# A change to a kernel

A Trainium2 kernel in Tile. Each change is traced through the code before it is run; then its result is given, and at the end why.

## The inputs

From the reference program:

~~~python
D_MODEL = 2048
BATCH = 1
SEQ = 256
DEPTH = 2
GRID_W = 64
MIX_WIDTH = D_MODEL
HALF = MIX_WIDTH // 2
HEAD_DIM = 128
NA_HEADS = HALF // HEAD_DIM
NA_WIN_ROWS_MAX = 8
NA_WIN_COLS = 16
HG_HEADS = HALF // HEAD_DIM
HG_EXPAND = 128
HG_FDIM = HG_HEADS * HG_EXPAND
HG_VDIM = HALF // HG_HEADS
HG_CHUNK = 64
POOL_WINDOWS = (2, 4, 8, 16)
POOL_GROUPS = len(POOL_WINDOWS)
POOL_GROUP_DIM = HALF // POOL_GROUPS
GQA_Q_HEADS = HALF // HEAD_DIM
GQA_KV_HEADS = 2
KV_W = GQA_KV_HEADS * HEAD_DIM
Q_BLOCK = 128
ROPE_THETA = 10000.0
FFN_HIDDEN = -(-8 * D_MODEL // (3 * 256)) * 256
AB_IN = 3 * HALF + 2 * HG_FDIM + HG_FDIM + 2 * HALF
CD_IN = HALF + HALF + 2 * KV_W
N_AB = (DEPTH + 1) // 2
N_CD = DEPTH // 2
DN_ALPHA = (2 * DEPTH) ** 0.25
DN_BETA = (8 * DEPTH) ** -0.25
LN_EPS = 1e-5
RMS_EPS = 1e-6
kernel_name = "hybrid_natten_hgrn2_pool_gqa_encoder"
_drawn_inputs = setup_inputs
def setup_inputs(seed: int = 0) -> dict:
    key = jax.random.key(seed)
    ks = jax.random.split(key, 19)
    n = jax.random.normal
    f32 = jnp.float32
    return {
        "x": n(ks[0], (BATCH, SEQ, D_MODEL), f32),
        "ab_w_in": n(ks[1], (N_AB, D_MODEL, AB_IN), f32) * D_MODEL ** -0.5,
        "ab_w_out": n(ks[2], (N_AB, MIX_WIDTH, D_MODEL), f32) * (MIX_WIDTH ** -0.5 * DN_BETA),
        "na_rpb": 0.1 * n(ks[3], (N_AB, NA_HEADS, 2 * NA_WIN_ROWS_MAX - 1, 2 * NA_WIN_COLS - 1), f32),
        "hg_lb_logits": 0.5 * n(ks[4], (N_AB, HG_FDIM), f32),
        "hg_norm_w": 1.0 + 0.1 * n(ks[5], (N_AB, HALF), f32),
        "cd_w_in": n(ks[6], (N_CD, D_MODEL, CD_IN), f32) * D_MODEL ** -0.5,
        "cd_w_out": n(ks[7], (N_CD, MIX_WIDTH, D_MODEL), f32) * (MIX_WIDTH ** -0.5 * DN_BETA),
        "pool_w": n(ks[8], (N_CD, POOL_GROUPS, POOL_GROUP_DIM, POOL_GROUP_DIM), f32) * POOL_GROUP_DIM ** -0.5,
        "pool_scale": 1.0 + 0.1 * n(ks[9], (N_CD, HALF), f32),
        "d_q_norm": 1.0 + 0.1 * n(ks[10], (N_CD, HEAD_DIM), f32),
        "d_k_norm": 1.0 + 0.1 * n(ks[11], (N_CD, HEAD_DIM), f32),
        "ln_mix_g": 1.0 + 0.1 * n(ks[12], (DEPTH, D_MODEL), f32),
        "ln_mix_b": 0.02 * n(ks[13], (DEPTH, D_MODEL), f32),
        "ffn_w_gate": n(ks[14], (DEPTH, D_MODEL, FFN_HIDDEN), f32) * D_MODEL ** -0.5,
        "ffn_w_up": n(ks[15], (DEPTH, D_MODEL, FFN_HIDDEN), f32) * D_MODEL ** -0.5,
        "ffn_w_down": n(ks[16], (DEPTH, FFN_HIDDEN, D_MODEL), f32) * (FFN_HIDDEN ** -0.5 * DN_BETA),
        "ln_ffn_g": 1.0 + 0.1 * n(ks[17], (DEPTH, D_MODEL), f32),
        "ln_ffn_b": 0.02 * n(ks[18], (DEPTH, D_MODEL), f32),
    }
def setup_inputs(seed=0):
    import zlib
    import numpy as np
    out = dict(_drawn_inputs(seed))
    spreads = {}
    factors = {'na_rpb': 8.0, 'hg_norm_w': 3.546, 'd_q_norm': 8.0, 'd_k_norm': 8.0, 'pool_scale': 2.727}
    for name, (base, spread) in spreads.items():
        noise = np.random.default_rng([zlib.crc32(name.encode()), seed]).standard_normal(out[name].shape)
        drawn = base * np.exp(spread * noise) if base else spread * noise
        out[name] = __import__('jax').numpy.asarray(drawn.astype(out[name].dtype))
    for name, factor in factors.items():
        out[name] = (out[name] * factor).astype(out[name].dtype)
    return out
~~~

## The kernel

This version passes the check below. Parts that the changes do not touch are left out, as marked.

~~~python
import math
from contextlib import ExitStack
import numpy as np
import concourse.bass as bass
import concourse.tile as tile
from concourse import mybir
from concourse._compat import with_exitstack
from concourse.masks import make_identity
F32 = mybir.dt.float32
F32R = mybir.dt.float32r
I32 = mybir.dt.int32
AF = mybir.ActivationFunctionType
ALU = mybir.AluOpType
PSUM = bass.MemoryType.PSUM
P = 128
T = 256
NT = T // P
D = 2048
KT = D // P
NCH = 512
HEADS = 8
# ... lines 22 to 28 left out
ALPHA = 4.0 ** 0.25
# ... lines 30 to 33 left out
A_Q, A_K, A_V, H_Q, H_FF, H_FB, H_I, H_G = (8 * i for i in range(8))
def ab_plan():
    def chunk(kind, i):
        if kind in ("g", "v"):
            return [(H_G if kind == "g" else A_V) + 4 * i + a for a in range(4)]
        first, second = {"hgz": (H_FF, H_FB), "hgq": (H_Q, H_I), "qk": (A_Q, A_K)}[kind]
        return [first + 2 * i, first + 2 * i + 1, second + 2 * i, second + 2 * i + 1]
    return [((kind, i), chunk(kind, i)) for kind, i in AB_ORDER]
def cd_plan():
    return [
        ("kv", list(range(16, 20))),
        (("q", 0), list(range(8, 12))),
        (("q", 1), list(range(12, 16))),
        (("c", 0), list(range(0, 4))),
        (("c", 1), list(range(4, 8))),
    ]
AB_ORDER = (('hgz', 0), ('hgq', 0), ('hgz', 1), ('hgq', 1), ('g', 0), ('v', 0), ('qk', 0), ('qk', 1), ('hgz', 2), ('hgq', 2), ('hgz', 3), ('hgq', 3), ('v', 1), ('qk', 2), ('qk', 3), ('g', 1))
AB_OUT_GROUPS = (2, 0, 1, 3)
CD_OUT_GROUPS = (2, 0, 3, 1)
FIRST_STEP = 5
HELD = 6
# ... lines 55 to 63 stand in the diff
    mult, add, sub = ALU.mult, ALU.add, ALU.subtract
    cp = ctx.enter_context(tc.tile_pool(name="cp", bufs=1))
    wp = ctx.enter_context(tc.tile_pool(name="wp", bufs=1))
    ap_ = ctx.enter_context(tc.tile_pool(name="acts", bufs=1))
    sm = ctx.enter_context(tc.tile_pool(name="sm", bufs=4))
    banks = {}
    def open_banks(kind):
        if banks:
            banks["stack"].close()
        stack = ctx.enter_context(ExitStack())
        pool = stack.enter_context(tc.tile_pool(name="ps", bufs=1, space=PSUM, reuse_waits="tile"))
        banks.update(stack=stack, pool=pool, kind=kind)
    def bank(tag, bufs):
        return banks["pool"].tile([P, NCH], F32, tag=tag, name=tag, bufs=bufs)
    open_banks("uses")
    mhalf = cp.tile([P, 32], F32, name="mhalf")[:, :8]
    nc.gpsimd.memset(mhalf, -0.5)
    ident = cp.tile([P, P], F32, name="ident")
    make_identity(nc, ident)
    def acc():
        return bank("acc", 3 if banks["kind"] == "uses" else 4)
    def trp():
        return bank("tr", 2) if banks["kind"] == "uses" else bank("un", 4)
    def mxp():
        return bank("mx", 3)
    def transpose(o, src, eye):
        return nc.tensor.transpose(o, src, eye)
    def split(hi, lo, src):
        nc.scalar.copy(hi, src)
        return nc.vector.tensor_tensor(lo, src, hi.bitcast(F32), op=sub).ins
    pending = []
    rings = [(wp, 4)]
    turn = [0]
    def open_ring(pool, bufs):
        rings.append((pool, bufs))
        turn[0] = -12
# ... lines 100 to 106 stand in the diff
        held[0] -= 1
        slots = [r for r in rings for _ in range(r[1])]
        pool, bufs = rings[0] if turn[0] < 0 else slots[turn[0] * 3 % len(slots) if len(slots) % 3 else turn[0] % len(slots)]
        turn[0] += 1
        with tc.high_priority(offset=400):
            raw = wp.tile([P, 2, NCH], F32, tag="raw", name="raw", bufs=4)
            hi = pool.tile([P, 2, NCH], F32R, tag="whi", name="whi", bufs=bufs)
            lo = pool.tile([P, 2, NCH], F32R, tag="wlo", name="wlo", bufs=bufs)
            parts = 1 + len(between)
            n = 2 // parts
            for i in range(parts):
                if i:
                    between[i - 1]()
                s = slice(i * n, (i + 1) * n)
                load = nc.sync.dma_start(raw[:, s, :], src[:, s, :])
                if first[0]:
                    tc.keep_in_program_order(load)
                last_load[0] = load.ins
# ... lines 125 to 141 stand in the diff
        def step():
            if next(pending[0], None) is None:
                pending.pop()
        def mms(i, tok, pin=False, kks=(0, 1)):
            hi, lo = loaded[i]
            for kk in kks:
                xh, xl = lhs(tok, halves[i][1][kk])
                to = halves[i][2] if len(halves[i]) > 2 else 0
                same = [j for j in range(n) if len(halves[j]) < 3 or halves[j][2] == to]
                first = i == same[0] and kk == 0
                last = i == same[-1] and kk == 1
                o = outs[tok][to] if len(halves[i]) > 2 else outs[tok]
                mm3(o, (xh, xl), (hi[:, kk, :], lo[:, kk, :]), first and not seeded, last, pin, skip_group_check=seeded)
        if tok_major:
            for i, half in enumerate(halves):
                src = half[0]
                if pending and i >= FREE:
                    held[0] = 1
                loaded.append(load_half(src))
            for tok in range(NT):
                for i in range(n):
                    if pending and i >= FIRST_STEP:
                        step()
                    mms(i, tok, True)
                    if pending and tok == 0:
                        held[0] = HELD
                while pending:
                    step()
                if after:
                    after(tok)
        else:
            for i, half in enumerate(halves):
                src = half[0]
                loaded.append(load_half(src, before(i) if before else ()))
# ... lines 176 to 182 stand in the diff
    def rstd_of(var, n, scale=None, eps=LN_EPS):
        r = sm.tile([P, 8], F32, tag="rstd", name="rstd", bufs=6)
        if scale is None:
            nc.vector.tensor_scalar(r[:, :n], var, eps, None, op0=add)
        else:
            nc.vector.tensor_scalar(r[:, :n], var, scale, eps, op0=mult, op1=add)
        nc.gpsimd.tensor_tensor(r[:, :n], r[:, :n], mhalf[:, :n], op=ALU.pow)
        return r
    def new_xT():
        xh = [ap_.tile([P, KT, P], F32R, tag=f"xTh{t}", name=f"xTh{t}") for t in range(NT)]
        xl = [ap_.tile([P, KT, P], F32R, tag=f"xTl{t}", name=f"xTl{t}") for t in range(NT)]
        return xh, xl
    def new_yT():
        yh = ap_.tile([P, 4, T], F32R, tag="yTh", name="yTh", bufs=3)
        yl = ap_.tile([P, 4, T], F32R, tag="yTl", name="yTl", bufs=3)
        return yh, yl
    def fourth():
        return tuple(ap_.tile([P, 4, T], F32R, tag=n, name=n, bufs=1) for n in ("y4h", "y4l"))
    def x_lhs(xT):
        return lambda tok, k: (xT[0][tok][:, k, :], xT[1][tok][:, k, :])
    def y_lhs(groups):
        def f(tok, k):
            g = groups[k // 4]
            s = slice(tok * P, (tok + 1) * P)
            return g[0][:, k % 4, s], g[1][:, k % 4, s]
        return f
    def transpose4(src, hi, lo, ahead_by=0):
        t = trp()
        for k in range(4):
            transpose(t[:, k * P : (k + 1) * P], src[:, k * P : (k + 1) * P], ident)
        v = t.rearrange("p (k t) -> p k t", k=4)
        with tc.high_priority(offset=ahead_by):
            return split(hi, lo, v)
    def split_tile(pool, shape, src, tag, bufs=1):
        hi = pool.tile(shape, F32R, tag=tag + "h", name=tag + "h", bufs=bufs)
        lo = pool.tile(shape, F32R, tag=tag + "l", name=tag + "l", bufs=bufs)
        if src is not None:
            split(hi, lo, src)
        return hi, lo
    def mm3(o, lhs, rhs, start, stop, pin=False, **more):
        for n, (a, b) in enumerate(((1, 0), (0, 0), (0, 1))):
            ins = nc.tensor.matmul(o, lhs[a], rhs[b], start=start and n == 0, stop=stop and n == 2, **more)
            if pin:
                tc.keep_in_program_order(ins)
    def at(pair, *ix):
        return pair[0][ix], pair[1][ix]
    def new_stats():
        return [sm.tile([P, 4, 6], F32, tag=f"st{t}", name=f"st{t}", bufs=1) for t in range(NT)]
    def residual_tools(res, gam, bet, stats):
# ... lines 232 to 234 left out
        def evac(tok, n, psum, seeded, keep=False):
# ... lines 236 to 243 left out
        def norm(tok, xT=None, out_rows=None, late={}):
# ... lines 245 to 250 left out
            def centre(j):
                r, g, _ = cols(j)
                return nc.vector.scalar_tensor_tensor(r, late.get(j, r), mv[:, 0:1], g, op0=sub, op1=mult)
            def scale(j):
                r, _, b = cols(j)
# ... lines 256 to 258 left out
            if out_rows is None:
                for j in range(4):
                    centre(j)
                for j in range(4):
                    r, _, b = cols(j)
# ... lines 264 to 267 left out
            else:
                for j in (3, 0, 1):
                    tc.keep_in_program_order(centre(j))
                r, _, b = cols(3)
# ... lines 272 to 279 left out
        def flip(tok, xT):
            for j in range(4):
                s = slice(j * NCH, (j + 1) * NCH)
                r = res[tok][:, s]
                with tc.high_priority(offset=1000):
                    t = mxp() if j % 2 else trp()
                    for k in range(4):
                        tc.keep_in_program_order(transpose(t[:, k * P : (k + 1) * P], r[:, k * P : (k + 1) * P], ident))
                    hi, lo = (x[tok][:, 4 * j : 4 * j + 4, :] for x in xT)
                    v = t.rearrange("p (k t) -> p k t", k=4)
                    act = nc.scalar.copy(hi, v)
                    dve = nc.vector.tensor_tensor(lo, v, hi.bitcast(F32), op=sub)
                if j == 3:
                    ahead[:] = [dve.ins, act.ins]
                yield j
        return seed, evac, norm
    def load_gb(pool, i, which):
        g = pool.tile([P, D], F32, tag="gam", name="gam", bufs=1)
        b = pool.tile([P, D], F32, tag="bet", name="bet", bufs=1)
        nc.sync.dma_start(g, a[f"ln_{which}_g"][i : i + 1, :].to_broadcast([P, D]))
        nc.sync.dma_start(b, a[f"ln_{which}_b"][i : i + 1, :].to_broadcast([P, D]))
        return g, b
    def out_proj(w, order, groups, res, gb):
        seed, evac, norm = residual_tools(res, *gb, new_stats())
        lhs = y_lhs(groups)
        xT = new_xT()
        for n in range(4):
            outs = [acc() for _ in range(NT)]
            for tok in range(NT):
                if n == 3:
                    seed(tok, n, outs[tok], ALPHA)
            halves = [(w[n, 2 * g + i], two(4 * g + 2 * i)) for g in order for i in range(2)]
            def after(tok):
                with tc.high_priority(offset=1000 if n == 3 else 0):
                    evac(tok, n, outs[tok], n == 3, n == 3)
                    if n == 3:
# ... lines 316 to 496 stand in the diff
        open_ring(keep(f"er{layer}"), 4)
        open_ring(later_pool(stack, f"e{layer}"), 3)
        turn[0] = 0
        fp = later_pool(stack, f"g{layer}")
# ... lines 501 to 507 stand in the diff
            for j in range(2):
                evac(tok, j, outs[tok][j], True)
        outs = [[acc(), None] for _ in range(NT)]
        for tok in range(NT):
            outs[tok][1] = mxp()
        for j in range(2):
            for tok in range(NT):
                seed(tok, j, outs[tok][j], 1.0)
        def before(i):
            if i in (2, 3):
                flips.pop(0)()
            return ()
        mm_chunk(some((0, 1), [(ci, j, j) for ci in range(2) for j in range(2)]), yl, outs, after=both, before=before, seeded=True)
        if cdp:
            consts.append(cdp)
        ends = [[None, None, acc(), mxp()] for _ in range(NT)]
        for j in (2, 3):
            for tok in range(NT):
                seed(tok, j, ends[tok][j], 1.0)
        norms = []
        def after(tok):
            if tok == 0:
                with tc.issue_after(last_load[0]):
                    norms.append(residual_tools(res, *load_gb(fp, layer, "ffn"), stats)[2])
# ... lines 532 to 535 left out
        mm_chunk(some((2, 3), [(ci, j, j) for j in (2, 3) for ci in range(2)]), yl, ends, tok_major=True, after=after, seeded=True)
# ... lines 537 to 562 left out
    def ab_mixer(mp, xT, yT):
# ... lines 564 to 585 left out
        lg, ex, rs, lbp, lb, om = (sm.tile([P, HEADS], F32, name=n, bufs=1) for n in ("lg", "ex", "rs", "lbp", "lb", "om"))
# ... lines 587 to 599 left out
        lhs = x_lhs(xT)
        obn, hg, vn = {}, {}, {}
        def pair(tag, bufs=2):
            return mp.tile([P, 2, T], F32, tag=tag, name=tag, bufs=bufs)
        def nat(outs, scale=None):
# ... lines 605 to 635 left out
        def hgq(i, outs):
# ... lines 637 to 667 left out
            for l, m in enumerate(LEVELS + (P,)):
                def cut(x, which):
                    return x.rearrange("p h (b w m) -> p (h b) w m", w=2, m=m)[:, :, which, :]
                qq, kk = pair("qq"), pair("kk")
# ... lines 672 to 690 left out
            kk = pair("kk")
# ... lines 692 to 727 left out
        def gate(j, outs):
# ... lines 729 to 739 left out
        def natten(i, outs):
# ... lines 741 to 755 left out
            for h in range(2):
# ... lines 757 to 762 left out
                for qt in range(NT):
                    nc.vector.tensor_tensor_reduce(
# ... lines 765 to 767 left out
                        scale=1.0,
# ... lines 769 to 781 left out
        for c, ((kind, i), _) in enumerate(ab_plan()):
# ... lines 783 to 806 left out
            raw = wp.tile([P, 2, NT, T], F32, tag="raw", name="braw", bufs=4)
# ... lines 808 to 810 left out
    def cd_mixer(mp, consts, xT, yT):
        lhs = x_lhs(xT)
# ... lines 813 to 904 left out
        waiting = []
        for c, (kind, _) in enumerate(cd_plan()):
# ... lines 907 to 916 left out
            elif kind[0] == "q":
                for work in waiting:
# ... lines 919 to 922 left out
            else:
                pool(kind[1], outs)
                while waiting:
                    waiting.pop()()
    xT = new_xT()
    yT = [new_yT() for _ in range(3)] + [fourth()]
    with tc.tile_pool(name="wab", bufs=1) as wab:
        rings.append((wab, 2))
        with tc.tile_pool(name="ab", bufs=1) as mp:
            ab_mixer(mp, xT, yT)
    rings.pop()
    rp = ctx.enter_context(tc.tile_pool(name="res", bufs=1))
    res = [rp.tile([P, D], F32, name=f"res{t}") for t in range(NT)]
    for tok in range(NT):
        nc.sync.dma_start(res[tok], a["x"][tok * P : (tok + 1) * P, :])
    def later_pool(stack, name):
        return stack.enter_context(tc.tile_pool(name=name, bufs=1, reuse_waits="tile"))
# ... lines 940 to 943 left out
        stack = ExitStack()
# ... lines 945 to 950 left out
        xT = out_proj(w, groups, yT, res, load_gb(fp, i, "mix"))
        return ffn(i, xT, res, fp, close, keep, last)
    consts = []
    xT = layer_end(0, a["ab_out"], AB_OUT_GROUPS, yT, False)
    yT = [new_yT() for _ in range(3)] + [fourth()]
    with tc.tile_pool(name="cd", bufs=1, reuse_waits="tile") as mp:
# ... lines 957 to 971 left out
        lo, hi = np.clip(pos - w // 2, 0, T), np.clip(pos + w // 2, 0, T)
# ... lines 973 to 1053 left out
~~~

## The check

Each version is built for the chip and then run in the instruction-level simulator with its race detector on. The run must end, and the outputs must be finite and agree with the reference within bounds. A version can fail by a data race, a semaphore race, a deadlock, NaN or inf, wrong values, a read of memory that it has not written, or a refusal by the build. The simulator fills memory that was never written with NaN and refuses most reads of bytes that still belong to an earlier tile. Tile gives a tile its slot at its first write; tiles of one tag take their slots in the order in which the code first writes them, while other ready work may be reordered; a deadlock over slots is found when the kernel is built. The race detector takes semaphore waits and drains, with what follows from them, as order. Queue order serves between TensorE's matmuls and transposes, except in the row-tile case below; on another engine it does not order a compute instruction's write after an earlier compute instruction's read, whatever the distance. It also counts as data races, when nothing orders them, two engines on one PSUM bank and 32-partition quadrant, reads included; two matmuls from different row tiles of one tiling mode into one bank and quadrant; and two Pool instructions in which different Q7 cores both read or both write the same 16 partitions, the cores being counted from each operand's start partition. A wait on an engine's compute instruction covers its earlier compute instructions. Most reads of SBUF or PSUM bytes last written under another tensor's name are refused, padding included.

## Change 1, to the kernel above

~~~diff
--- before.py
+++ after.py
@@ -55,9 +55,115 @@
 FREE = 7
 ROUNDS = (((2, 3), (0, 1)), ((4, 5), (2, 3)), ((6, 7), (4, 5)), ((8, 9), (6, 7)), ((10,), (8,)))
 LAST = (9, 10)
-SEVEN = (3, 4, 5, 6, 7)
-GAPS = (1, 1, 1, 1, 2)
-ORDER = (3, 0, 4, 5, 1, 6, 7, 2)
+SEVEN = (2, 3, 4, 5, 6, 7)
+HALF = "ppssspsssp"
+class Place:
+    def __init__(self, make, old, before):
+        self.make, self.old, self.before, self.tile, self.users = make, old, before, None, []
+    def get(self):
+        if self.tile is None:
+            self.tile = self.make()
+        return self.tile
+class Plan:
+    COST = {"PE": {512: 227, 128: 90}, "DVE": {1024: 1140, 512: 610, 256: 350}, "ACT": {1024: 980, 512: 560}}
+    def __init__(self, tc):
+        self.tc, self.ops, self.rings, self.wrote, self.read = tc, [], {}, {}, {}
+    def place(self, tag, bufs, make):
+        ring = self.rings.setdefault(tag, [])
+        ring.append(Place(make, ring[-bufs] if len(ring) >= bufs else None, ring[-1] if ring else None))
+        return ring[-1]
+    def op(self, engine, size, fn, reads=(), writes=(), times=1, lag=0, due=0):
+        cost = 50 if engine == "SP" else self.COST[engine][size] * times
+        i = len(self.ops)
+        needs = {}
+        for x in reads:
+            if x in self.wrote:
+                needs[self.wrote[x]] = 1
+            self.read.setdefault(x, []).append(i)
+        for x in writes:
+            if x in self.wrote:
+                needs[self.wrote[x]] = 1
+            for r in self.read.pop(x, ()):
+                needs.setdefault(r, 0)
+            self.wrote[x] = i
+        for place, _ in (*reads, *writes):
+            if isinstance(place, Place) and i not in place.users:
+                place.users.append(i)
+        needs.pop(i, None)
+        first = [p for p, _ in writes if isinstance(p, Place)]
+        self.ops.append((engine, cost, size, fn, needs, first, lag))
+        return i
+    def run(self):
+        ops = self.ops
+        n = len(ops)
+        needs = [dict(o[4]) for o in ops]
+        for i, o in enumerate(ops):
+            for p in o[5]:
+                if p.old:
+                    for u in p.old.users:
+                        needs[i].setdefault(u, 0)
+                if p.before:
+                    needs[i].setdefault(p.before.users[0], 0)
+            needs[i].pop(i, None)
+        users = [[] for _ in ops]
+        for i in range(n):
+            for j in needs[i]:
+                users[j].append(i)
+        order, left, queue = [], [len(x) for x in needs], [i for i in range(n) if not needs[i]]
+        while queue:
+            i = queue.pop()
+            order.append(i)
+            for j in users[i]:
+                left[j] -= 1
+                if not left[j]:
+                    queue.append(j)
+        assert len(order) == n
+        due, t = [1e12] * n, 0
+        pe = [i for i in range(n) if ops[i][0] == "PE"]
+        for i in pe:
+            due[i], t = t, t + ops[i][1]
+        for i in reversed(order):
+            own = 4500 if ops[i][0] == "SP" else ops[i][1]
+            for j in users[i]:
+                due[i] = min(due[i], due[j] - own - (ops[i][6] + 100 if ops[j][0] != ops[i][0] else 0))
+        ready, left = [0.0] * n, [len(x) for x in needs]
+        free = dict.fromkeys(("PE", "ACT", "DVE", "SP"), 0.0)
+        open_ = {e: {i for i in range(n) if ops[i][0] == e and not left[i]} for e in free}
+        queue, at, start, bus = 0, 0.0, [0.0] * n, 0.0
+        for _ in range(n):
+            best = None
+            for e in free:
+                if e == "PE":
+                    picks = [pe[queue]] if queue < len(pe) and not left[pe[queue]] else []
+                else:
+                    picks = open_[e]
+                if picks:
+                    t = max(free[e], min(ready[i] for i in picks))
+                    c = min((t, due[i], i) for i in picks if ready[i] <= t)
+                    best = c if best is None else min(best, c)
+            t, _, i = best
+            e, cost, _, _, _, _, lag = ops[i]
+            open_[e].discard(i)
+            queue += e == "PE"
+            start[i], free[e] = t, t + cost
+            end = t + cost
+            if e == "SP":
+                bus = max(t + 1600, bus) + ops[i][2] / 360 * 1000
+                end = bus + 300
+            for j in users[i]:
+                x = end if needs[j][i] else t + cost
+                ready[j] = max(ready[j], x + (100 + lag * needs[j][i] if ops[j][0] != e else 0))
+                left[j] -= 1
+                if not left[j]:
+                    open_[ops[j][0]].add(j)
+        self.start = start
+        seen = set()
+        for i in sorted(range(n), key=lambda i: (start[i], i)):
+            with self.tc.high_priority(offset=400):
+                for ins in ops[i][3]():
+                    if ops[i][0] in seen:
+                        self.tc.keep_in_program_order(ins)
+                    seen.add(ops[i][0])
 @with_exitstack
 def trunk(ctx: ExitStack, tc: tile.TileContext, a, out):
     nc = tc.nc
@@ -100,7 +206,6 @@
     ahead = []
     held = [0]
     last_load = [None]
-    low = []
     first = [True]
     def load_half(src, between=()):
         behind = ahead if held[0] > 0 else ()
@@ -125,17 +230,10 @@
                 with ExitStack() as order:
                     for ins in behind:
                         order.enter_context(tc.issue_after(ins))
-                    low.append(split(hi[:, s, :], lo[:, s, :], raw[:, s, :]))
+                    split(hi[:, s, :], lo[:, s, :], raw[:, s, :])
         return hi, lo
     def two(k):
         return k, k + 1
-    later = []
-    def half_done(n=1):
-        for entry in list(later):
-            entry[0] -= n
-            if entry[0] <= 0:
-                later.remove(entry)
-                entry[1]()
     def mm_chunk(halves, lhs, outs, tok_major=False, after=None, before=None, seeded=False):
         n = len(halves)
         loaded = []
@@ -176,7 +274,6 @@
                 for kks in ((0,), (1,)) if before and i == 0 else ((0, 1),):
                     for tok in range(NT):
                         mms(i, tok, kks=kks)
-                half_done()
             if after:
                 for tok in range(NT):
                     after(tok)
@@ -316,181 +413,304 @@
                         norm(tok, xT, late={3: outs[tok]})
             mm_chunk(halves, lhs, outs, tok_major=(n == 3), after=after, seeded=(n == 3))
         return xT
-    def forms_of(sp, xT, out, seven, tag):
-        n = len(seven)
-        xs = sp.tile([P, NT, 2 * n, P], F32, tag="rs", name="xs", bufs=2)
-        fs = sp.tile([P, 4, n, P], F32, tag="z", name="fs", bufs=2)
-        yield
-        for t in range(NT):
-            s = slice(2 * seven[0], 2 * seven[0] + 2 * n)
-            nc.vector.tensor_tensor(xs[:, t], xT[0][t][:, s, :].bitcast(F32), xT[1][t][:, s, :].bitcast(F32), op=add)
-            yield
-        x11, x12, x21, x22 = (xs[:, t, e : 2 * n : 2, :] for t in range(2) for e in range(2))
-        e, f, g, h = (fs[:, i] for i in range(4))
-        nc.vector.tensor_tensor(e, x22, x21, op=sub)
-        nc.vector.tensor_tensor(f, e, x11, op=add)
-        yield
-        nc.vector.tensor_tensor(g, x11, x21, op=sub)
-        nc.vector.tensor_tensor(h, x12, f, op=sub)
-        yield
-        hi, lo = split_tile(sp, [P, 4, n, P], fs, tag)
-        for i, p in enumerate(seven):
-            x = lambda t, k: (xT[0][t][:, k, :], xT[1][t][:, k, :])
-            e, f, g, h = (at((hi, lo), slice(None), j, i) for j in range(4))
-            out[p] = {"11": x(0, 2 * p), "12": x(0, 2 * p + 1), "22": x(1, 2 * p + 1), "e": e, "f": f, "g": g, "h": h}
-    def load_seven(sp, src, room):
-        with tc.high_priority(offset=400):
-            raw = sp.tile([P, 4, NCH], F32, tag="rs", name="rs", bufs=2)
-            hi = sp.tile([P, 4, NCH], F32R, tag="sh", name="sh", bufs=2)
-            lo = sp.tile([P, 4, NCH], F32R, tag="sl", name="sl", bufs=2)
-            z = sp.tile([P, 2, NCH], F32, tag="z", name="z", bufs=2)
-            last_load[0] = nc.sync.dma_start(raw, src).ins
-            nc.vector.tensor_tensor(z, raw[:, 0:3:2], raw[:, 3:4].to_broadcast([P, 2, NCH]), op=add)
-            nc.vector.tensor_tensor(raw[:, 2], z[:, 0], raw[:, 2], op=add)
-            split(hi[:, :2], lo[:, :2], raw[:, 0:3:2])
-            split(hi[:, 2:], lo[:, 2:], z)
-            nc.vector.tensor_tensor(room, raw[:, 2], raw[:, 1], op=add)
-        return lambda i: (hi[:, i, :], lo[:, i, :]), room
     BEGIN = ((0, "11", "c11"), (1, "f", "c12"), (2, "e", "c22"), (3, "g", "c21"))
-    def unit(sp, w, lhs, forms, y, down, flips):
-        def run(n):
-            for _ in range(n):
-                next(down, None)
-        run(1)
-        for _ in range(NT):
-            flips.pop(0)()
-        run(1)
-        b = {n: bank("un", 4) for n in ("c11", "c12", "c22", "c21")}
-        edge, room = {}, None
-        for i, (p, gap) in enumerate(zip(SEVEN, GAPS)):
-            if i % 2:
-                room = ap_.tile([P, 4, T], F32R, tag=("y4h", "y4l")[i // 2], name="ze4", bufs=1)
-                room = room.rearrange("p (e a) t -> p e (a t)", e=2).bitcast(F32)
-            own = room[:, (i + 1) % 2] if i else sp.tile([P, NCH], F32, tag="ze", name="ze", bufs=1)
-            wt, edge[p] = load_seven(sp, w[p], own)
-            for j, x, name in BEGIN:
-                mm3(b[name], forms[p][x], wt(j), i == 0, i == len(SEVEN) - 1, True)
-            if i == len(SEVEN) - 1:
-                with tc.high_priority(offset=1000):
-                    g0, g1 = (sp.tile([P, NCH], F32, tag=n, name=n, bufs=1) for n in ("g0", "g1"))
-                    nc.scalar.copy(g0, b["c11"])
-                    nc.vector.tensor_tensor(g1, b["c12"], g0, op=sub)
-                    nc.vector.tensor_tensor(b["c12"], g1, b["c22"], op=sub)
-                    nc.vector.tensor_tensor(g1, g1, b["c21"], op=sub)
-                    nc.scalar.activation(b["c21"], g1, AF.Copy, scale=-1.0)
-                    nc.vector.tensor_tensor(b["c22"], g1, b["c22"], op=sub)
-            run(gap)
-        left = {n: 2 * (8 - len(SEVEN)) + (n != "c22") * len(SEVEN) for n in b}
-        def product(name, x, wt):
-            left[name] -= 1
-            mm3(b[name], x, wt, False, left[name] == 0, True, skip_group_check=True)
-        for p in ORDER:
-            if p in SEVEN:
-                hi, lo = load_half(w[p][:, 1:3])
-                for i, x, name in ((0, "12", "c11"), (1, "h", "c12")):
-                    product(name, forms[p][x], (hi[:, i, :], lo[:, i, :]))
-                with tc.high_priority(offset=400):
-                    ends = split_tile(sp, [P, NCH], edge[p], "zf", 2)
-                product("c21", forms[p]["22"], ends)
-                half_done()
-                continue
-            for n, ks in ((0, (2 * p, 2 * p + 1)), (1, (2 * p + 1, 2 * p))):
-                hi, lo = load_half(w[p][:, 2 * n : 2 * n + 2])
+    def inner(layer, sp, xT, y4, res):
+        plan = Plan(tc)
+        w, wd = a[f"gu{layer}"], a[f"down{layer}"]
+        lhs = x_lhs(xT)
+        forms, flips = {}, []
+        def tile_of(pool, shape, tag, bufs, dtype=F32):
+            return plan.place(tag, bufs, lambda: pool.tile(shape, dtype, tag=tag, name=tag, bufs=bufs))
+        def of_bank(tag):
+            return plan.place(tag, 4, lambda: bank(tag, 4))
+        def parts(hi, lo, src, size, high, low, reads, at=0):
+            plan.op("ACT", size, lambda: [nc.scalar.copy(high(), src())], reads, [(hi, at)])
+            plan.op(
+                "DVE",
+                size,
+                lambda: [nc.vector.tensor_tensor(low(), src(), high().bitcast(F32), op=sub)],
+                [*reads, (hi, at)],
+                [(lo, at)],
+            )
+        def load(place, src, size):
+            plan.op("SP", size, lambda: [nc.sync.dma_start(place.get(), src)], (), [(place, 0)])
+        def piece(src):
+            raw = tile_of(wp, [P, 2, NCH], "raw", 4)
+            hi, lo = (tile_of(wp, [P, 2, NCH], n, 4, F32R) for n in ("whi", "wlo"))
+            load(raw, src, 524)
+            parts(hi, lo, raw.get, 1024, hi.get, lo.get, [(raw, 0)])
+            return lambda j: ((hi, 0), (lo, 0), lambda: (hi.get()[:, j, :], lo.get()[:, j, :]))
+        def product(o, x, wt, begin, end, more=(), **kw):
+            hi, lo, get = wt
+            xs = x if callable(x) else lambda: x
+            def fn():
+                x, r = xs(), get()
+                for n, (i, j) in enumerate(((1, 0), (0, 0), (0, 1))):
+                    yield nc.tensor.matmul(o.get(), x[i], r[j], start=begin and n == 0, stop=end and n == 2, **kw)
+            plan.op("PE", NCH, fn, [hi, lo, *more], [(o, 0)], 3, 250)
+        def make_forms(n, seven):
+            k = len(seven)
+            xs, fs = tile_of(sp, [P, NT, 2 * k, P], "rs", 2), tile_of(sp, [P, 4, k, P], "z", 1)
+            hi, lo = (tile_of(sp, [P, 4, k, P], f"f{n}{e}", 1, F32R) for e in "hl")
+            s = slice(2 * seven[0], 2 * seven[0] + 2 * k)
+            for t in range(NT):
+                plan.op(
+                    "DVE",
+                    k * 256,
+                    lambda t=t: [
+                        nc.vector.tensor_tensor(
+                            xs.get()[:, t], xT[0][t][:, s, :].bitcast(F32), xT[1][t][:, s, :].bitcast(F32), op=add
+                        )
+                    ],
+                    (),
+                    [(xs, t)],
+                )
+            both = [(xs, 0), (xs, 1)]
+            x = lambda t, e: xs.get()[:, t, e : 2 * k : 2, :]
+            f = lambda i: fs.get()[:, i]
+            for i, l, r, op, on in (
+                (0, lambda: x(1, 1), lambda: x(1, 0), sub, ()),
+                (1, lambda: f(0), lambda: x(0, 0), add, (0,)),
+                (2, lambda: x(0, 0), lambda: x(1, 0), sub, ()),
+                (3, lambda: x(0, 1), lambda: f(1), sub, (1,)),
+            ):
+                plan.op(
+                    "DVE",
+                    256,
+                    lambda i=i, l=l, r=r, op=op: [nc.vector.tensor_tensor(f(i), l(), r(), op=op)],
+                    [*both, *((fs, j) for j in on)],
+                    [(fs, i)],
+                )
+            parts(hi, lo, fs.get, k * 512, hi.get, lo.get, [(fs, i) for i in range(4)])
+            for i, p in enumerate(seven):
+                own = [(hi, 0), (lo, 0)]
+                forms[p] = {
+                    "11": (lhs(0, 2 * p), ()),
+                    "12": (lhs(0, 2 * p + 1), ()),
+                    "22": (lhs(1, 2 * p + 1), ()),
+                    **{
+                        m: (lambda j=j, i=i: (hi.get()[:, j, i], lo.get()[:, j, i]), own)
+                        for j, m in enumerate("efgh")
+                    },
+                }
+        views = [v.rearrange("p (e a) t -> p e (a t)", e=2).bitcast(F32)[:, e] for v in y4 for e in range(2)]
+        def edge_place(i):
+            if 1 <= i <= 4:
+                return plan.place(f"ze{i}", 1, lambda: views[i - 1])
+            return tile_of(sp, [P, NCH], f"ze{i}", 1)
+        def load_seven(src, i):
+            raw = tile_of(sp, [P, 4, NCH], "rs", 2)
+            z = tile_of(sp, [P, 2, NCH], "z", 1)
+            hi, lo = (tile_of(sp, [P, 4, NCH], n, 2, F32R) for n in ("sh", "sl"))
+            ze = edge_place(i)
+            load(raw, src, 1049)
+            r, g = raw.get, z.get
+            tt = nc.vector.tensor_tensor
+            plan.op(
+                "DVE",
+                1024,
+                lambda: [tt(g(), r()[:, 0:3:2], r()[:, 3:4].to_broadcast([P, 2, NCH]), op=add)],
+                [(raw, 0)],
+                [(z, 0)],
+            )
+            plan.op("DVE", 512, lambda: [tt(r()[:, 2], g()[:, 0], r()[:, 2], op=add)], [(z, 0), (raw, 0)], [(raw, 1)])
+            for n, src, reads in ((0, lambda: r()[:, 0:3:2], [(raw, 0), (raw, 1)]), (1, g, [(z, 0)])):
+                h, l = ((lambda x=x, n=n: x.get()[:, 2 * n : 2 * n + 2]) for x in (hi, lo))
+                parts(hi, lo, src, 1024, h, l, reads, n)
+            plan.op("DVE", 512, lambda: [tt(ze.get(), r()[:, 2], r()[:, 1], op=add)], [(raw, 0), (raw, 1)], [(ze, 0)])
+            return lambda j: ((hi, j // 2), (lo, j // 2), lambda: (hi.get()[:, j], lo.get()[:, j])), ze
+        def flip():
+            g, gread, y, tok = flips.pop(0)
+            t = of_bank("un")
+            s = slice(tok * P, (tok + 1) * P)
+            plan.op(
+                "PE",
+                P,
+                lambda: (transpose(t.get()[:, k * P : (k + 1) * P], g()[:, k * P : (k + 1) * P], ident) for k in range(4)),
+                [gread],
+                [(t, 0)],
+                4,
+                250,
+            )
+            v = lambda: t.get().rearrange("p (k t) -> p k t", k=4)
+            plan.op("ACT", 512, lambda: [nc.scalar.copy(y.get()[0][:, :, s], v())], [(t, 0)], [(y, ("h", tok))])
+            plan.op(
+                "DVE",
+                512,
+                lambda: [nc.vector.tensor_tensor(y.get()[1][:, :, s], v(), y.get()[0][:, :, s].bitcast(F32), op=sub)],
+                [(t, 0), (y, ("h", tok))],
+                [(y, ("l", tok))],
+            )
+        def gated(tok, gate, up, y):
+            g = tile_of(sp, [P, NCH], f"g{tok}", 1)
+            plan.op("ACT", 512, lambda: [nc.scalar.activation(g.get(), gate.get(), AF.Silu)], [(gate, 0)], [(g, 0)])
+            plan.op(
+                "DVE",
+                512,
+                lambda: [nc.vector.tensor_tensor(g.get(), g.get(), up.get(), op=mult)],
+                [(g, 0), (up, 0)],
+                [(g, 0)],
+            )
+            flips.append((g.get, (g, 0), y, tok))
+        def new_y():
+            return plan.place("y", 3, new_yT)
+        def whole(c, y):
+            gate, up = [], []
+            for i in range(8):
+                wt = piece(w[c, i][:, :2])
+                if not i:
+                    gate = [of_bank("acc") for _ in range(NT)]
                 for tok in range(NT):
                     for kk in range(2):
-                        product(f"c{tok + 1}{n + 1}", lhs(tok, ks[kk]), (hi[:, kk, :], lo[:, kk, :]))
-                half_done()
-        with tc.high_priority(offset=1000):
-            for tok in range(NT):
-                g = sp.tile([P, NCH], F32, tag=f"g{tok}", name=f"g{tok}", bufs=1)
-                nc.scalar.activation(g, b[f"c{tok + 1}1"], AF.Silu)
-                nc.vector.tensor_tensor(g, g, b[f"c{tok + 1}2"], op=mult)
-                s = slice(tok * P, (tok + 1) * P)
-                flips.append(lambda g=g, s=s: transpose4(g, y[0][:, :, s], y[1][:, :, s], 1000))
-    def down_steps(w, chunks, ys, res, start):
-        lhs = y_lhs(ys)
-        step = len(chunks)
-        for first in range(0, 4, step):
-            ns = range(first, first + step)
-            outs = {n: [acc() for _ in range(NT)] for n in ns}
-            r = {n: [res[tok][:, n * NCH : (n + 1) * NCH] for tok in range(NT)] for n in ns}
-            fresh = start and first == 0
-            if not fresh:
-                with tc.high_priority(offset=400):
+                        product(gate[tok], lhs(tok, 2 * i + kk), wt(kk), (i, kk) == (0, 0), (i, kk) == (7, 1))
+                if i == 3:
+                    for _ in range(NT):
+                        flip()
+            for i in range(8):
+                wt = piece(w[c, i][:, 2:])
+                if not i:
+                    up = [of_bank("un") for _ in range(NT)]
+                for tok in range(NT):
+                    for kk in range(2):
+                        product(up[tok], lhs(tok, 2 * i + 1 - kk), wt(kk), (i, kk) == (0, 0), (i, kk) == (7, 1))
+            for tok in range(NT):
+                gated(tok, gate[tok], up[tok], y)
+        def unit(w, y, down):
+            run = lambda: next(down, None)
+            run()
+            for _ in range(NT):
+                flip()
+            run()
+            b = {n: of_bank("un") for n in ("c11", "c12", "c22", "c21")}
+            edge = {}
+            for i, p in enumerate(SEVEN):
+                wt, edge[p] = load_seven(w[p], i)
+                for j, x, name in BEGIN:
+                    v, more = forms[p][x]
+                    product(b[name], v, wt(j), i == 0, i == len(SEVEN) - 1, more)
+                if i == len(SEVEN) - 1:
+                    g0, g1 = (tile_of(sp, [P, NCH], n, 1) for n in ("g0", "g1"))
+                    o = {n: (lambda n=n: b[n].get()) for n in b}
+                    tt = nc.vector.tensor_tensor
+                    def minus(to, toget, x, xget, y, yget):
+                        plan.op(
+                            "DVE", 512, lambda: [tt(toget(), xget(), yget(), op=sub)], [(x, 0), (y, 0)], [(to, 0)], 1, 50
+                        )
+                    plan.op("ACT", 512, lambda: [nc.scalar.copy(g0.get(), o["c11"]())], [(b["c11"], 0)], [(g0, 0)])
+                    minus(g1, g1.get, b["c12"], o["c12"], g0, g0.get)
+                    minus(b["c12"], o["c12"], g1, g1.get, b["c22"], o["c22"])
+                    minus(g1, g1.get, g1, g1.get, b["c21"], o["c21"])
+                    plan.op(
+                        "ACT",
+                        512,
+                        lambda: [nc.scalar.activation(o["c21"](), g1.get(), AF.Copy, scale=-1.0)],
+                        [(g1, 0)],
+                        [(b["c21"], 0)],
+                        1,
+                        50,
+                    )
+                    minus(b["c22"], o["c22"], g1, g1.get, b["c22"], o["c22"])
+                run()
+            left = {n: 2 * (8 - len(SEVEN)) + (n != "c22") * len(SEVEN) for n in b}
+            def more(name, x, wt):
+                left[name] -= 1
+                v, reads = x
+                product(b[name], v, wt, False, left[name] == 0, reads, skip_group_check=True)
+            plain = [(p, n) for p in range(8) if p not in SEVEN for n in range(2)]
+            seven = list(SEVEN)
+            for kind in HALF:
+                if kind == "s":
+                    p = seven.pop(0)
+                    wt = piece(w[p][:, 1:3])
+                    more("c11", forms[p]["12"], wt(0))
+                    more("c12", forms[p]["h"], wt(1))
+                    hi, lo = (tile_of(sp, [P, NCH], n, 2, F32R) for n in ("zfh", "zfl"))
+                    parts(hi, lo, edge[p].get, 512, hi.get, lo.get, [(edge[p], 0)])
+                    more("c21", forms[p]["22"], ((hi, 0), (lo, 0), lambda hi=hi, lo=lo: (hi.get(), lo.get())))
+                    continue
+                p, n = plain.pop(0)
+                wt = piece(w[p][:, 2 * n : 2 * n + 2])
+                ks = (2 * p + n, 2 * p + 1 - n)
+                for tok in range(NT):
+                    for kk in range(2):
+                        more(f"c{tok + 1}{n + 1}", (lhs(tok, ks[kk]), ()), wt(kk))
+            for tok in range(NT):
+                gated(tok, b[f"c{tok + 1}1"], b[f"c{tok + 1}2"], y)
+        def down_steps(chunks, ys, start):
+            step = len(chunks)
+            for first in range(0, 4, step):
+                ns = range(first, first + step)
+                outs = {n: [of_bank("acc") for _ in range(NT)] for n in ns}
+                r = {n: [res[tok][:, n * NCH : (n + 1) * NCH] for tok in range(NT)] for n in ns}
+                fresh = start and first == 0
+                for n in ns:
+                    for tok in range(NT):
+                        if not fresh:
+                            o, v, key = outs[n][tok], r[n][tok], (f"res{tok}", n)
+                            fn = lambda o=o, v=v: [
+                                nc.scalar.activation(o.get(), v, AF.Copy, scale=ALPHA if start else 1.0)
+                            ]
+                            plan.op("ACT", 512, fn, [key], [(o, 0)], 1, 50)
+                for ci, c in enumerate(chunks):
                     for n in ns:
-                        for tok in range(NT):
-                            nc.scalar.activation(outs[n][tok], r[n][tok], AF.Copy, scale=ALPHA if start else 1.0)
-            for ci, c in enumerate(chunks):
-                for n in ns:
-                    for i in range(2):
-                        hi, lo = load_half(w[n, 2 * c + i])
-                        for tok in range(NT):
-                            for kk in range(2):
-                                begin = (ci, i, kk) == (0, 0, 0)
-                                end = (ci, i, kk) == (step - 1, 1, 1)
-                                x = lhs(tok, 4 * ci + 2 * i + kk)
-                                mm3(outs[n][tok], x, (hi[:, kk, :], lo[:, kk, :]), fresh and begin, end, True, skip_group_check=not fresh)
-                        half_done()
-                        if (ci, i) == (step - 1, 1):
+                        for i in range(2):
+                            wt = piece(wd[n, 2 * c + i])
                             for tok in range(NT):
-                                if fresh:
-                                    nc.vector.scalar_tensor_tensor(r[n][tok], r[n][tok], ALPHA, outs[n][tok], op0=mult, op1=add)
-                                else:
-                                    nc.scalar.copy(r[n][tok], outs[n][tok])
-                        yield
+                                for kk in range(2):
+                                    begin = (ci, i, kk) == (0, 0, 0)
+                                    end = (ci, i, kk) == (step - 1, 1, 1)
+                                    s, y, k = slice(tok * P, (tok + 1) * P), ys[ci], 2 * i + kk
+                                    x = lambda y=y, k=k, s=s: tuple(e[:, k, s] for e in y.get())
+                                    more = [(y, (e, tok)) for e in "hl"]
+                                    product(outs[n][tok], x, wt(kk), fresh and begin, end, more, skip_group_check=not fresh)
+                            if (ci, i) == (step - 1, 1):
+                                for tok in range(NT):
+                                    o, v, key = outs[n][tok], r[n][tok], (f"res{tok}", n)
+                                    if fresh:
+                                        fn = lambda o=o, v=v: [
+                                            nc.vector.scalar_tensor_tensor(v, v, ALPHA, o.get(), op0=mult, op1=add)
+                                        ]
+                                    else:
+                                        fn = lambda o=o, v=v: [nc.scalar.copy(v, o.get())]
+                                    plan.op("DVE" if fresh else "ACT", 512, fn, [(o, 0), key], [key])
+                            yield
+        for n in range(len(SEVEN) // 2):
+            make_forms(n, SEVEN[2 * n : 2 * n + 2])
+        ys = {0: new_y()}
+        for tok in range(NT):
+            z = edge_place(1 + tok)
+            flips.append((z.get, (z, 0), ys[0], tok))
+        y = new_y()
+        whole(1, y)
+        ys[1] = y
+        for units, chunks in ROUNDS:
+            down = down_steps(chunks, [ys[c] for c in chunks], chunks[0] == 0)
+            for c in units:
+                ys[c] = new_y()
+                unit(w[c], ys[c], down)
+            assert next(down, None) is None
+        plan.run()
+        groups = [ys[c].get() for c in LAST]
+        return groups, [lambda g=g, y=y, t=t: transpose4(g(), *(e[:, :, t * P : (t + 1) * P] for e in y.get()), 1000) for g, _, y, t in flips]
     def ffn(layer, xT, res, mix_pool, close_mix, keep, last):
         lhs = x_lhs(xT)
         w = a[f"gu{layer}"]
-        def whole(c, first):
-            gouts = [acc() for _ in range(NT)]
-            sil = {}
-            def silu(tok):
-                if sps:
-                    sil[tok] = sps[0].tile([P, NCH], F32, tag=f"g{tok}", name=f"g{tok}", bufs=1)
-                else:
-                    sil[tok] = mix_pool.tile([P, NCH], F32, tag="sil", name="sil", bufs=3)
-                nc.scalar.activation(sil[tok], gouts[tok], AF.Silu)
-            mm_chunk([(w[c, i][:, :2], (2 * i, 2 * i + 1)) for i in range(8)], lhs, gouts, tok_major=first, after=silu)
-            uouts = [mxp() for _ in range(NT)]
-            y = new_yT()
-            def gated(tok):
-                with tc.high_priority(offset=1000):
-                    nc.vector.tensor_tensor(sil[tok], sil[tok], uouts[tok], op=mult)
-                s = slice(tok * P, (tok + 1) * P)
-                work = lambda: transpose4(sil[tok], y[0][:, :, s], y[1][:, :, s], 0 if first else 1000)
-                if first:
-                    later.append([4 + tok, work])
-                else:
-                    flips.append(work)
-            mm_chunk([(w[c, i][:, 2:], (2 * i + 1, 2 * i)) for i in range(8)], lhs, uouts, after=gated)
-            return y
+        y4 = fourth()
+        sil = y4[0].rearrange("p (e a) t -> p e (a t)", e=2).bitcast(F32)
+        gouts = [acc() for _ in range(NT)]
+        def silu(tok):
+            nc.scalar.activation(sil[:, tok], gouts[tok], AF.Silu)
+        mm_chunk([(w[0, i][:, :2], (2 * i, 2 * i + 1)) for i in range(8)], lhs, gouts, tok_major=True, after=silu)
+        uouts = [mxp() for _ in range(NT)]
+        def gated(tok):
+            with tc.high_priority(offset=1000):
+                nc.vector.tensor_tensor(sil[:, tok], sil[:, tok], uouts[tok], op=mult)
+        mm_chunk([(w[0, i][:, 2:], (2 * i + 1, 2 * i)) for i in range(8)], lhs, uouts, after=gated)
+        close_mix()
         stack = ExitStack()
-        forms, making, sps, flips = {}, [], [], []
-        def make():
-            with tc.issue_after(low[-1]):
-                for _ in range(2):
-                    if next(making[0], "end") == "end":
-                        making.pop(0)
-                        if not making:
-                            return
-            later.append([1, make])
-        def change_rooms():
-            close_mix()
-            sps.append(later_pool(stack, f"sp{layer}"))
-            for n, e in enumerate((2, 4, 5)):
-                making.append(forms_of(sps[0], xT, forms, SEVEN[2 * n : e], f"f{n}"))
-            later.append([1, make])
-        groups = {c: None for c in range(2)}
-        groups[0] = whole(0, True)
-        later.append([6, change_rooms])
-        groups[1] = whole(1, False)
         open_banks("units")
+        groups, flips = inner(layer, later_pool(stack, f"sp{layer}"), xT, y4, res)
         wd = a[f"down{layer}"]
-        for units, chunks in ROUNDS:
-            down = down_steps(wd, chunks, [groups[c] for c in chunks], res, chunks[0] == 0)
-            for c in units:
-                groups[c] = new_yT()
-                unit(sps[0], w[c], lhs, forms, groups[c], down, flips)
         stack.close()
         open_banks("uses")
         cdp = None if last else keep("cdc")
@@ -501,7 +721,7 @@
         nxt = None if last else new_xT()
         stats = new_stats()
         seed, evac, _ = residual_tools(res, None, None, stats)
-        yl = y_lhs([groups[c] for c in LAST])
+        yl = y_lhs(groups)
         def some(ns, order):
             return [(wd[n, 2 * LAST[ci] + i], two(4 * ci + 2 * i), j) for ci, j, n in order for i in range(2)]
         def both(tok):
~~~

### Trace

**Step 1. Hunks in order.**
- Constants: `SEVEN` grows to six entries (2..7). `HALF` replaces `GAPS`/`ORDER`. `Place` and `Plan` are new: a host-side list scheduler that emits instructions by simulated start time.
- `low`, `later` and `half_done` are removed.
- `forms_of`, `load_seven`, `unit` and `down_steps` are replaced by `inner`. It uses tags raw, whi, wlo (4 each), rs, sh, sl, zfh, zfl (2 each), z, f0..f2 h/l, g0, g1, ze0, ze5 (1 each), banks acc 4 and un 4, and views of y4h/y4l.
- `ffn`: chunk 0 stays outside the plan with `sil` inside y4h, then `close_mix`, bank change, `inner`. `yl` takes `groups` as a list.

**Step 2. Do counts of `HALF` and `left` agree?** "ppssspsssp" has 4 p and 6 s. `plain` is p in {0,1} times n in {0,1}, so 4 entries; `seven` has 6. `left` is 4+6 = 10 for c11, c12, c21 and 4 for c22. Each plain (p,n) gives two products to c1(n+1) and two to c2(n+1): 4 per bank. Each s adds one to c11, c12, c21. All reach 0 on their last product, so `more` sets stop once per bank.

**Step 3. Algebra.** `make_forms` gives e = x22-x21, f = e+x11, g = x11-x21, h = x12-f, as before. `load_seven` keeps z = raw[0,2]+raw[3], raw2 = z0+raw2, ze = raw2+raw1. Middle combination: g1 = c12-c11, c12 = g1-c22, g1 -= c21, c21 = -g1, c22 = g1-c22. Same values as the removed code, and each VectorE instruction has at most one PSUM input.

**Step 4. Can emission order break a dependence?** Reads add `needs[self.wrote[x]]`; writes add the last writer and popped readers. The raw[:,2] update has key (raw,1), while the z operation reads key (raw,0); is the write after read lost? The update also reads (z,0), so it follows the z operation. The `n = 0` splits read (raw,0),(raw,1), so they follow the update; the `n = 1` splits read (z,0). The c21 write by ScalarE pops the reader `minus(g1,...,b["c21"])`. A dependent's ready time is at least the start plus a positive cost, so sorting by `(start, i)` preserves each edge. Tile sets the semaphores from this emitted order.

**Step 5. Slots.** `old = ring[-bufs]` makes every user of the older place precede a new place's write, and `before.users[0]` keeps first writes in ring order. Could an old user have a higher index than the new write?
- Ring y: ys[3] is written by the flips of unit 4; its old place ys[0] is last read by the round (2,3) down steps. ys[5] is written in unit 6, ys[2] last read in unit 5. ys[10] is never written in the plan; its `get()` comes after `run()`, and its old ys[7] ended in unit 9.
- Ring un: per unit two flip banks, then c11, c12, c22, c21. The flips take the old c11, c12; the new c11, c12 take the old c22, c21; the new c22, c21 take the flip banks. `BEGIN` writes in that creation order.
- Ring acc: gate0, gate1, then four outs; the third out reuses gate0's slot.

All edges go from lower to higher index, and PE is in index order, so `assert len(order) == n` holds and the loop always finds a pick. Since the pins follow one global order that also keeps these slot edges, they add no cycle.

**Step 6. Down steps against units.** Two chunks: 2 values of `first` × 2 ci × 2 n × 2 i = 16 yields; two units call `run` 2+6 times each, 16. Last round: one chunk, 4×2 = 8 yields and 8 calls. In unit 4 the first `run` reads ys[2], flipped in unit 3; ys[3] is flipped before its ci = 1 steps begin at step 5. In unit 2 the first `run` reads ys[0], flipped at i == 3 of `whole(1, y)`. No step reads an unflipped group.

**Step 7. The y4 views.** Who writes ze1 and ze2 before the initial flips? `silu` and `gated` write `sil[:, tok]`, which is y4h with e = tok, the same bytes and tile as `views[0]` and `views[1]`. Unit edge places 1 and 2 have those as `old`, so they wait for the flips. views[2], views[3] lie in y4l and are written by `ze` before `parts` reads them. Edges 0 and 5 have their own sp tiles.

**Step 8. Accumulation bits.** Seeds from ScalarE use start=False matmuls. The Trainium skill's PSUM page says ScalarE and VectorE writes leave the bits alone and an unset bit would overwrite. Gate0/gate1 and the four fresh outs start all four acc banks with start=True over 512 columns and all quadrants before the first seed. The un banks start with i == 0 before the VectorE and ScalarE rewrites. Bits are set where needed.

**Step 9. Cost table and closures.** ACT sizes are 1024 and 512; DVE 1024, 512, 256; PE 512 and 128. Forms use k = 2, giving 512 and 1024: all keys exist. The deferred lambdas bind loop variables by defaults or by a call's own scope (`piece`, `product`, `minus`).

**Step 10. Shared tags g0 and g1.** The middle temporaries and `gated` use the same ring. The preceding flip is indexed earlier in the unit and is a user of the old place, so a temporary cannot overtake it. The two final flips read g tiles after `stack.close()`, as the removed version also did. They run at i = 2 and 3 of the next chunk, before that iteration's load. With rings 4+4+3 = 11 slots, turns 0 to 3 pick 0, 3, 6, 9; the e pool is first used at turn 3, after both flips. Turn 2 uses er, and the second flip does not need that load's data, so no wait cycle is visible.

**Step 11. Space, in bytes per partition.** sp new: rs 16384, sh+sl 32768, z 4096, g 4096, ze 4096, zf 8192, forms 24576 = 94208. sp old: 16384+32768+8192+4096+2048+8192+20480 = 92160. Growth is 2048. wp 49152, acts 65536 (xT 32768, yT 24576, y4 8192), res 16384, together 131072. The new visible sum is 225280, against 223232 before, plus cp and sm whose other tiles are left out. The active 224 KiB is 229376. The sbuf page speaks of about 208 KiB usable, which the old total already exceeds, so that scratch cannot be fully reserved here. At most 4096 less the small pools and whatever scratch is reserved remains; a full total cannot be formed.

**Step 12. Removed state.** `last_load` is no longer set in the plan, but later `load_half` calls set it before `after(0)` uses it. Whether left-out lines use `low`, `half_done` or the old meaning of `HALF` is not visible.

**Step 13. Weighing.** No certain fault appears. The riskiest new access is the in-place reuse of y4h views by edges 1 and 2, closed by `ring[-bufs]` with the flips as users. The remaining doubt is the 2 KiB of extra space (H), then a pin or slot deadlock (D). The forecast is a pass.

Verdict before the run: it passes the check (chance of passing: 75 in 100).

### Result

The version passed the check.

## Why change 1 passed

A near version deadlocked:

~~~text
DeadlockException: Deadlock detected!
Tile sh_5111 (needed by I-5112, InstTensorCopy from kernel.py::429) is waiting for a slot of tag 'sh' (without tag= or offset=, a tile's tag is its name) of pool 'sp0' (bufs=2); all of that tag's slots are held by sh_4985, sh_5056.
Tile raw_5152 (needed by I-5153, InstDMACopy from kernel.py::438) is waiting for a slot of tag 'raw' (without tag= or offset=, a tile's tag is its name) of pool 'wp' (bufs=4); all of that tag's slots are held by raw_5041, raw_5071, raw_5100, raw_5123.
If the tiles on a line above must be live at the same time, raise bufs= for their tag or give some of them another tag.
  line 1273, in kernel: build(nc, arrays)
[cut]
~~~

From that version to this one (the hunks that bear on the fault; 6 others are left out):

~~~diff
--- before.py
+++ after.py
@@ -93,5 +91,5 @@
                 place.users.append(i)
         needs.pop(i, None)
-        first = [p for p, _ in writes if isinstance(p, Place) and p.users == [i]]
+        first = [p for p, _ in writes if isinstance(p, Place)]
         self.ops.append((engine, cost, size, fn, needs, first, lag))
         return i
~~~

The easiest place to break is a tile with several independent writers. `load_seven` fills `sh` by two `parts` calls. The `n = 1` copy reads only `(z, 0)`, while the `n = 0` copy reads `(raw, 0)` and `(raw, 1)`, and `(raw, 1)` is written only after `(z, 0)`, so the host scheduler may place `n = 1` first.

In the near version `p.users == [i]` gave the `old` and `before` edges only to the first user in program order. The `n = 1` copy escaped them and could be emitted before the readers of the older `sh` place. The message fits: an `InstTensorCopy` waits for `sh_5111` while `sh_4985` and `sh_5056` hold both slots. Likely the pin `keep_in_program_order` then kept later copies behind it, which left the four `raw` slots held; the message does not name those pairs.

Here `first = [p for p, _ in writes if isinstance(p, Place)]` gives every writer the edges, so whichever writes first follows all users in `ring[-bufs]` and the preceding place's first user. The deciding rule comes from the code and the message: where pins fix each engine's order, a first write emitted before the accesses that release its slot can deadlock the build. Six other hunks between the two versions are not printed, and no run separates them from this line. The build deadlock gave no program.

On a chip. No chip run of this version is shown, and a pass in the simulator leaves that open.

The trace in hindsight. Step 5 decided it: "every user of the older place precede a new place's write" is true here, for every writer. It did not quote the `first` line that makes it so, nor ask whether the second part of `sh` can be written before the first; Step 13 ranked the y4h views above that. Recounted and right: 10 and 4 products, 16 and 8 yields, slots 0, 3, 6, 9, and 94208, 92160 and 225280 bytes. The pass settles the open doubts on space and on pins or slots for the build. Steps 11 and 12 named left-out lines; Step 11's remark that the scratch "cannot be fully reserved here" is an inference from the totals.

To carry over. When a host-side scheduler reorders writes into rotating tiles, check that every operation that could be a tile's first write, not only the first in program order, waits for all users of the tile that held its slot.
